# A change to a kernel

A Trainium2 kernel in raw Bass. Each change is traced through the code before it is run; then its result is given, and at the end why.

## The inputs

From the reference program:

~~~python
D_MODEL = 1024
BATCH = 1
SEQ = 256
DEPTH = 2
DEC_BATCH = 8
DEC_SEQ = 8
PAST_LEN = 2048
PAGE_SIZE = 128
SSD_HEAD_DIM = 64
SSD_WIDTH = D_MODEL
SSD_HEADS = SSD_WIDTH // SSD_HEAD_DIM
SSD_GROUPS = 2
SSD_STATE = 128
CONV_WIDTH = 4
CONV_DIM = SSD_WIDTH + 2 * SSD_GROUPS * SSD_STATE
SSD_CHUNK = 128
RET_HEADS = 4
RET_WIDTH = D_MODEL
RET_V_DIM = RET_WIDTH // RET_HEADS
RET_QK_DIM = RET_V_DIM // 2
RET_CHUNK = 128
ROPE_BASE = 10000.0
MIX_WIDTH = SSD_WIDTH + RET_WIDTH
IN_SIZES = (SSD_WIDTH, CONV_DIM, SSD_HEADS, RET_HEADS * RET_QK_DIM, RET_HEADS * RET_QK_DIM, RET_WIDTH, RET_WIDTH)
IN_DIM = SSD_WIDTH + CONV_DIM + SSD_HEADS + 2 * RET_HEADS * RET_QK_DIM + 2 * RET_WIDTH
N_MEM = 256
XA_HEADS = 4
XA_HEAD_DIM = D_MODEL // XA_HEADS
N_EGROUPS = 4
EXPERTS_PER_GROUP = 4
N_EXPERTS = N_EGROUPS * EXPERTS_PER_GROUP
TOP_K = 2
EXPERT_FF = D_MODEL // 2
RMS_EPS = 1e-6
kernel_name = 'hymba_ssd_retention_hmoe_decode_step'
~~~

The reference program's inputs, by name, type and shape:

~~~text
x_prompt: float32 [1, 256, 1024]
x_sample: float32 [8, 8, 1024]
mem_prompt: float32 [1, 256, 1024]
state_ssm: float32 [2, 8, 16, 64, 128]
state_conv: float32 [2, 8, 3, 1536]
state_ret: float32 [2, 8, 4, 128, 256]
cache_mem_k: float32 [2, 8, 256, 4, 256]
cache_mem_v: float32 [2, 8, 256, 4, 256]
norm_mix: float32 [2, 1024]
w_in: float32 [2, 1024, 5648]
conv_w: float32 [2, 4, 1536]
conv_b: float32 [2, 1536]
dt_bias: float32 [2, 16]
a_log: float32 [2, 16]
d_skip: float32 [2, 16]
ssd_gain: float32 [2, 1024]
ret_gain: float32 [2, 1024]
w_out: float32 [2, 2048, 1024]
norm_mem: float32 [2, 1024]
w_mq: float32 [2, 1024, 1024]
w_mk: float32 [2, 1024, 1024]
w_mv: float32 [2, 1024, 1024]
w_mo: float32 [2, 1024, 1024]
norm_ffn: float32 [2, 1024]
w_rg: float32 [2, 1024, 4]
b_rg: float32 [2, 4]
w_re: float32 [2, 1024, 16]
b_re: float32 [2, 16]
w_gate: float32 [2, 16, 1024, 512]
w_up: float32 [2, 16, 1024, 512]
w_down: float32 [2, 16, 512, 1024]
norm_final: float32 [1024]
~~~

## The kernel

This version passes the check below. Parts that the changes do not touch are left out, as marked.

~~~python
from contextlib import ExitStack
import numpy as np
import concourse.bass as bass
from concourse import mybir
F32 = mybir.dt.float32
ACT = mybir.ActivationFunctionType
ALU = mybir.AluOpType
AX = mybir.AxisListType
P = 128
DEPTH = 2
D = 1024
KD = D // P
SEQ = 256
DB, DS = 8, 8
NS = DB * DS
T = SEQ + NS
PAST = 2048
H, HD, G, N = 16, 64, 2, 128
CW = 4
CC = 12
RH, DK, DV = 4, 128, 256
M = 256
XH = 4
EG, EPG = 4, 4
E = 16
TOP_K = 2
FC = 4
EPS = 1e-6
CAP = 64
PAIRS = E // 2
ROPE_BASE = 10000.0
BANK = 512
TOK0 = [0, 128, 256]
TOKN = [128, 128, 64]
SLAB = KD * P
QUAD = 4 * SLAB
RING = 3
Q_V, Q_K, Q_Q, Q_XBC, Q_DT, Q_Z, Q_G = 0, 2, 3, 4, 7, 8, 10
Q_MEM = [12, 14, 17, 19]
Q_STATE = [13, 15, 16, 18]
Q_OUT = 20
Q_MQ = 24
Q_KC, Q_VC = 26, 30
Q_MO = 34
Q_MOE = 36
QUADS = Q_MOE + 3 * E
OWN = DB * (NS + DS)
REVS = QUADS // RING
assert QUADS % RING == 0 and Q_MOE % RING == 0
XW = CW - 1 + SEQ + DB * (CW - 1 + DS)
XS0 = CW - 1 + SEQ
XOUT = XW - (CW - 1)
def layout_of(sizes):
    at, n = {}, 0
    for name, size in sizes:
        at[name] = n
        n += size
    return at, n
CONSTS = [("ident", P), ("ones", P), ("half", P), ("eps", 1),
# ... lines 60 to 62 left out
CAT, CN = layout_of(CONSTS)
FIRST = CAT["rot"]
PARAMS = [("norm_mix", KD), ("norm_mem", KD), ("norm_ffn", KD), ("norm_final", KD), ("ssd_gain", KD),
          ("ret_gain", KD), ("d_skip", KD), ("conv_b", CC), ("conv_w", CC * CW), ("dt_bias", 1), ("a_log", 1),
          ("route_b", EG + E), ("route_w", KD * (EG + E))]
PAT, PN = layout_of(PARAMS)
def gammas():
    return 1.0 - 2.0 ** (-5.0 - np.arange(RH))
def constants():
    c = np.zeros((P, CN), np.float64)
    def put(name, a):
        c[:a.shape[0], CAT[name]:CAT[name] + a.shape[1]] = a
# ... lines 75 to 77 left out
    half = DK // 2
# ... lines 79 to 83 left out
    pos = np.concatenate([np.arange(SEQ), np.tile(PAST + np.arange(DS), DB)]).astype(np.float32)
    inv = (np.float32(ROPE_BASE) ** (-np.arange(half, dtype=np.float32) / np.float32(half))).astype(np.float32)
    ang = (pos[None, :] * inv[:, None]).astype(np.float32).astype(np.float64)
    put("cos", np.tile(np.cos(ang), (2, 1)))
    put("sin", np.tile(np.sin(ang), (2, 1)))
# ... lines 89 to 97 left out
    put("qdecay", np.tile(np.concatenate([np.exp((np.arange(P) + 1) * g) for g in lg])[None], (P, 1)))
    put("qdecay_s", np.tile(np.concatenate([np.exp((np.arange(NS) % DS + 1) * g) for g in lg])[None], (P, 1)))
# ... lines 100 to 104 left out
    put("restart", np.tile(start[None], (H, 1)))
    put("rank", np.tile(np.tri(EPG, EPG, -1).reshape(1, -1), (P, 1)))
    put("eps", np.full((P, 1), EPS))
    put("slots", np.tile(np.arange(1, CAP + 1.0)[None], (P, 1)))
    return c.astype(np.float32)
def build(nc, stream, params, consts, x_in, mem_in, y_out, st_out, conv_out, mk_out, mv_out):
    with ExitStack() as ctx:
        def sb(name, *shape):
            return ctx.enter_context(nc.sbuf_tensor(name, [P, *shape], F32))
        def sem(name):
            return ctx.enter_context(nc.semaphore(name))
# ... lines 116 to 121 left out
        work = sb("work", work_n)
# ... lines 123 to 140 left out
        spilt = ctx.enter_context(nc.sbuf_tensor("spilt", [P, DEPTH], mybir.dt.int32))
        psum = ctx.enter_context(nc.psum_tensor("psum", [P, 8, BANK], F32))
        def view(tensor, at, *shape):
            n = int(np.prod(shape))
            v = tensor[:, at:at + n]
            if len(shape) == 1:
                return v
            names = "abcd"[:len(shape)]
            return v.rearrange(f"p ({' '.join(names)}) -> p {' '.join(names)}",
                               **{k: s for k, s in zip(names, shape)})
# ... lines 151 to 180 left out
        xsum = view(work, 19980, 3, XH)
        chosen = view(work, 0, PAIRS, 3, 2 * CAP)
        h_tok = view(work, 3072, 3, D)
        h_packed = view(work, 6144, 2, KD, 2 * CAP)
        picked = view(work, 8192, 2, 3, 2 * CAP)
        picked_t = view(work, 8960, T)
        hidden = view(work, 9280, 4 * P)
# ... lines 188 to 196 left out
        NQ = 3 * (EG + E) // EPG
# ... lines 198 to 201 left out
        gsel = view(work, R0 + 200, 3, EG)
        sel = view(work, R0 + 220, 3, E)
        ranked = view(work, R0 + 270, 3, E)
        gates = view(work, R0 + 320, 3, E)
        gden = view(work, R0 + 370, 3)
        eden = view(work, R0 + 376, 3)
        most = view(work, R0 + 382, 1)
        spilt_gates = view(work, R0 + 400, 3, E)
        beats = view(work, R0 + 450, NQ, EPG, EPG)
        ties = view(work, R0 + 700, NQ, EPG, EPG)
        def k_(name, n, rows_=P, at=0):
            return cst[0:rows_, CAT[name] + at:CAT[name] + at + n]
# ... lines 214 to 251 left out
        s_kv = sem("s_kv")
        s_kvout = sem("s_kvout")
        s_own = sem("s_own")
        s_off = sem("s_off")
        s_offtok = sem("s_offtok")
        s_offt = sem("s_offt")
        s_otok = sem("s_otok")
        s_ott = sem("s_ott")
        s_batch = sem("s_batch")
        s_newst = sem("s_newst")
        s_store = [sem(f"s_store{i}") for i in range(2)]
        s_gated = sem("s_gated")
        s_sq6 = sem("s_sq6")
        s_pair6 = sem("s_pair6")
        s_sum6 = sem("s_sum6")
        s_rstd6 = sem("s_rstd6")
        s_mix = sem("s_mix")
        s_wout = sem("s_wout")
        s_xadd = sem("s_xadd")
        s_mem = sem("s_mem")
        s_mkv = sem("s_mkv")
        s_mkvout = sem("s_mkvout")
        s_vt = sem("s_vt")
        s_vtout = sem("s_vtout")
        s_mkstore = sem("s_mkstore")
        s_mvstore = sem("s_mvstore")
        s_qzero = sem("s_qzero")
        s_pzero = sem("s_pzero")
        s_q = sem("s_q")
        s_qout = sem("s_qout")
        s_xs = sem("s_xs")
        s_xmax = sem("s_xmax")
        s_xexp = sem("s_xexp")
        s_prob = sem("s_prob")
        s_pt = sem("s_pt")
        s_ptout = sem("s_ptout")
        s_xo = sem("s_xo")
        s_xoout = sem("s_xoout")
        s_route = sem("s_route")
        s_rv = sem("s_rv")
        s_ra = sem("s_ra")
        s_ht = sem("s_ht")
        s_htout = sem("s_htout")
        s_cnt = sem("s_cnt")
        s_chosen = sem("s_chosen")
        s_picked = sem("s_picked")
        s_pack = sem("s_pack")
        s_packout = sem("s_packout")
        s_ct = sem("s_ct")
        s_ctout = sem("s_ctout")
        s_gu = sem("s_gu")
        s_sg = sem("s_sg")
        s_hid = sem("s_hid")
        s_hidt = sem("s_hidt")
        s_hidtout = sem("s_hidtout")
        s_down = sem("s_down")
        s_y0 = sem("s_y0")
        s_y1 = sem("s_y1")
        s_spread = sem("s_spread")
        s_added = sem("s_added")
        s_spilt = sem("s_spilt")
        d_start = sem("d_start")
        d_loaded = sem("d_loaded")
        d_gt = sem("d_gt")
        d_grow = sem("d_grow")
        d_orow = sem("d_orow")
        d_gb = sem("d_gb")
        d_gbout = sem("d_gbout")
        d_gate = sem("d_gate")
        d_up = sem("d_up")
        d_sg = sem("d_sg")
        d_hid = sem("d_hid")
        d_down = sem("d_down")
        d_added = sem("d_added")
        d_end = sem("d_end")
        s_tstore = sem("s_tstore")
        s_ystore = sem("s_ystore")
        block = ctx.enter_context(nc.Block())
        NNORM = 3
        SUM_BANK = [0, 7, 7]
        gam = gammas()
        def quad(eng, L, q):
            eng.wait_ge(loaded[q % RING], 16 * (L * REVS + q // RING + 1))
            return ring[:, q % RING, :]
        def tok(t):
            return slice(TOK0[t], TOK0[t] + TOKN[t])
        def turned_by(L, i):
            return L * (10 - i % 2) + i // 2 + 1
        def own_blocks(a):
            return a.rearrange("p (b j) -> p b j", b=DB)[:, :, 0:DS]
        def heads_of(t):
            hb = BANK // TOKN[t]
            return hb, H // hb
# ... lines 345 to 372 left out
        def _(pe):
            riding = []
            def free(q):
                riding.append(freed[q % RING])
            def first(ins):
                for sm in riding:
                    ins.then_inc(sm, 1)
                riding.clear()
                return ins
            def sums_of_squares(L, k):
                done = (L * NNORM + k) * KD
                if k == 0:
                    for j in range(KD):
                        pe.wait_ge(s_sq, done + j + 1)
                        mm = pe.matmul(psum[:, SUM_BANK[k], 0:T], ones, h[:, j, :], start=(j == 0), stop=(j == KD - 1))
                else:
                    pe.wait_ge(s_acc, (L * 2 + k) * (KD - 2))
                    pe.matmul(psum[:, SUM_BANK[k], 0:T], ones, rstd[:], start=True, stop=False)
                    pe.wait_ge(s_sq, done + KD)
                    mm = pe.matmul(psum[:, SUM_BANK[k], 0:T], ones, squares[:, 1, :], start=False, stop=True)
                mm.then_inc(s_sum, 1)
            def products(out, w, base, step, rhs, norm=None):
                for j in range(KD):
                    if norm is not None:
                        pe.wait_ge(s_h, norm * KD + j + 1)
                    a = base + j * step
                    mm = pe.matmul(out, w[:, a:a + P], rhs[:, j, :], start=(j == 0), stop=(j == KD - 1))
                    if j == 0:
                        first(mm)
                return mm
            def transposes(outs_ins):
                for o, i in outs_ins:
                    mm = pe.transpose(o, i, ident[0:i.shape[0], 0:i.shape[0]])
                return mm
# ... lines 407 to 410 left out
                def project(q0, chunks, banks=4, fresh=False):
                    nonlocal n_proj
                    for c in chunks:
                        w = quad(pe, L, q0 + c // 4)
                        if n_proj >= 4:
                            pe.wait_ge(s_evac, L * 45 + n_proj + 1 - banks)
                        products(psum[:, n_proj % banks, 0:T], w, (c % 4) * SLAB, P, h,
                                 L * NNORM if fresh and c == 0 else None).then_inc(s_proj, 1)
                        n_proj += 1
                        if c % 4 == 3:
                            free(q0 + c // 4)
# ... lines 422 to 445 left out
                def turn(group, n):
                    nonlocal nt
                    if nt >= 4:
                        pe.wait_ge(s_tout[nt % 2], turned_by(L, nt - 4))
                    b = 4 + nt % 4
                    transposes([(psum[0:n, b, i * P:(i + 1) * P], src) for i, src in enumerate(group)])\
                        .then_inc(s_t, 1)
                    nt += 1
# ... lines 454 to 475 left out
                def scores_cb(t):
                    n = TOKN[t]
                    for g in range(G):
                        mm = pe.matmul(psum[0:n, 4, g * P:g * P + n], xbc[:, 8 + g, tok(t)], xbc[:, 10 + g, tok(t)],
                                       start=True, stop=True)
                    mm.then_inc(s_cb, 1)
                def broadcast(step):
                    if step in (0, 4, 8):
                        scores_cb(step // 4)
                    pe.wait_ge(s_rows, L * 10 + step + 1)
                    if step >= 2:
                        pe.wait_ge(s_exp, L * 10 + step - 1)
                    pe.matmul(psum[:, (5, 7)[step % 2], 0:BANK], ones[0:H, :], rows[0:H, :], start=True, stop=True)\
                        .then_inc(s_bc, 1)
# ... lines 490 to 493 left out
                def project_memory(chunks):
                    nonlocal n_mem
                    for _ in range(chunks):
                        c = n_mem
                        w = quad(pe, L, Q_MEM[c // 4])
                        if c >= 2:
                            pe.wait_ge(s_mkvout, L * 16 + c)
                        out = psum[:, c, 0:M] if c < 2 else psum[:, 4, M:2 * M]
                        products(out, w, (c % 4) * SLAB, P, mem).then_inc(s_mkv, 1)
                        n_mem += 1
                        if c % 4 == 3:
                            free(Q_MEM[c // 4])
                def chunk_states(t):
                    pe.wait_ge(s_xdec, L * 3 + t + 1)
                    for g in range(G):
                        mm = pe.matmul(psum[:, 2 + g, 0:BANK], b_tok[:, t, g * N:(g + 1) * N],
                                       x_tok[:, t, g * BANK:(g + 1) * BANK], start=True, stop=True)
                    mm.then_inc(s_cs, 1)
                def retention_scores(t):
                    n = TOKN[t]
                    for r in range(RH):
                        mm = pe.matmul(psum[0:n, 5, r * n:(r + 1) * n], kq[:, r, tok(t)], kq[:, RH + r, tok(t)],
                                       start=True, stop=True)
                    mm.then_inc(s_score, 1)
# ... lines 518 to 758 left out
            def moe(L):
                def turn_h(i):
                    t, half = i % 3, i // 3
                    if i >= 2:
                        pe.wait_ge(s_htout, L * 6 + i - 1)
                    transposes([(psum[0:TOKN[t], i % 2, c * P:(c + 1) * P], h[:, 4 * half + c, tok(t)])
                                for c in range(4)]).then_inc(s_ht, 1)
                for j in range(KD):
                    pe.wait_ge(s_h, (L * NNORM + 2) * KD + j + 1)
                    a = PAT["route_w"] + j * (EG + E)
                    for t in range(3):
                        mm = pe.matmul(psum[0:TOKN[t], 6, t * 32:t * 32 + EG + E], h[:, j, tok(t)],
                                       par[:, L, a:a + EG + E], start=(t + j == 0), stop=(j == KD - 1),
                                       skip_group_check=True)
                        if t + j == 0:
                            first(mm)
                mm.then_inc(s_route, 1)
                for i in range(3):
                    turn_h(i)
                pe.wait_ge(s_rv, 2 * L + 1)
                for t in range(3):
                    n = TOKN[t]
                    o = psum[:, 5, t * E:(t + 1) * E]
                    for tt in range(t):
                        pe.matmul(o, ones, sel[:, tt, :], start=(tt == 0), stop=False)
                    pe.matmul(o, k_("causal", P, n), sel[0:n, t, :], start=(t == 0), stop=True)
                for t in range(3):
                    n = TOKN[t]
                    mm = pe.matmul(psum[:, 5, 3 * E:4 * E], ones[0:n, :], sel[0:n, t, :], start=(t == 0), stop=(t == 2))
                mm.then_inc(s_cnt, 1)
                for i in range(3, 6):
                    turn_h(i)
                def pack(p, half):
                    n_p = L * PAIRS + p
                    if half == 0:
                        pe.wait_ge(s_chosen, n_p + 1)
                    if p > 0:
                        pe.wait_ge(s_packout, 2 * (n_p - 1) + half + 1)
                    for i in range(4):
                        j = 4 * half + i
                        for t in range(3):
                            n = TOKN[t]
                            mm = pe.matmul(psum[:, 4 + half, i * P:(i + 1) * P], h_tok[0:n, t, j * P:(j + 1) * P],
                                           chosen[0:n, p, t, :], start=(t == 0), stop=(t == 2))
                            if i + t == 0:
                                first(mm)
                    mm.then_inc(s_pack, 1)
                def gate_up(p, m):
                    q = Q_MOE + 6 * p + m
                    w = quad(pe, L, q)
                    for kk in range(2):
                        k = 2 * m + kk
                        for up in range(2):
                            for ab in range(2):
                                a = (2 * kk + ab) * D + up * BANK
                                mm = pe.matmul(psum[ab * CAP:(ab + 1) * CAP, up, :],
                                               h_packed[:, p % 2, k, ab * CAP:(ab + 1) * CAP], w[:, a:a + BANK],
                                               start=(k == 0), stop=(k == KD - 1))
                                if kk + up + ab == 0:
                                    first(mm)
                    if m == 3:
                        mm.then_inc(s_gu, 1)
                        free(q)
                    else:
                        mm.then_inc(freed[q % RING], 1)
                def down(p, m):
                    q = Q_MOE + 6 * p + 4 + m
                    w = quad(pe, L, q)
                    for ff in range(2):
                        f = 2 * m + ff
                        for half in range(2):
                            for ab in range(2):
                                a = (2 * ff + ab) * D + half * BANK
                                mm = pe.matmul(psum[ab * CAP:(ab + 1) * CAP, 2 + half, :],
                                               hidden_t[:, f, ab * CAP:(ab + 1) * CAP], w[:, a:a + BANK],
                                               start=(f == 0), stop=(f == FC - 1))
                                if ff + half + ab == 0:
                                    first(mm)
                            if f == FC - 1:
                                mm.then_inc(s_down, 1)
                    if m == 0:
                        mm.then_inc(freed[q % RING], 1)
                    elif p < PAIRS - 1:
                        free(q)
                    else:
                        pe.drain().then_inc(freed[q % RING], 1)
                def spread(p, js):
                    n_p = L * PAIRS + p
                    for j in js:
                        if j == 0:
                            pe.wait_ge(s_ctout, n_p + 1)
                            pe.wait_ge(s_y0, n_p + 1)
                        if j == 4:
                            pe.wait_ge(s_y1, n_p + 1)
                        if j >= 2:
                            pe.wait_ge(s_added, n_p * KD + j - 1)
                        pe.matmul(psum[:, 6 + j % 2, 0:T], y_pair[:, j * P:(j + 1) * P], picked_t,
                                  start=True, stop=True).then_inc(s_spread, 1)
                pe.wait_ge(s_htout, (L + 1) * 6)
                pack(0, 0)
                pack(0, 1)
                for p in range(PAIRS):
                    n_p = L * PAIRS + p
                    pe.wait_ge(s_packout, 2 * (n_p + 1))
                    if p > 0:
                        pe.wait_ge(s_sg, n_p)
                        pe.wait_ge(s_hid, n_p)
                    for m in range(4):
                        gate_up(p, m)
                        if m < 2 and p > 0:
                            spread(p - 1, range(4 * m, 4 * m + 4))
                        if m >= 2 and p + 1 < PAIRS:
                            pack(p + 1, m - 2)
                    pe.wait_ge(s_hid, n_p + 1)
                    if p > 0:
                        pe.wait_ge(s_added, n_p * KD)
                    first(transposes([(psum[:, 6, 0:P], hidden[:, 0:P])]))
                    transposes([(psum[:, 6, f * P:(f + 1) * P], hidden[:, f * P:(f + 1) * P])
                                for f in range(1, FC)]).then_inc(s_hidt, 1)
                    pe.wait_ge(s_picked, n_p + 1)
                    transposes([(psum[:, 7, TOK0[t]:TOK0[t] + TOKN[t]], picked[0:TOKN[t], p % 2, t, :])
                                for t in range(3)]).then_inc(s_ct, 1)
                    pe.wait_ge(s_hidtout, n_p + 1)
                    if p > 0:
                        pe.wait_ge(s_y0, n_p)
                        pe.wait_ge(s_y1, n_p)
                    for m in range(2):
                        down(p, m)
                spread(PAIRS - 1, range(KD))
                pe.wait_ge(s_spilt, L + 1)
                with pe.If(pe.value_load(spilt[0:1, L:L + 1], min_val=0, max_val=1) > 0):
                    dense(L)
                with pe.Else():
                    for sm, n in ((d_gt, 1), (d_gb, E), (d_gate, E * FC), (d_up, E * FC), (d_down, E * KD)):
                        pe.sem_inc(sm, n)
                sums_of_squares(L + 1, 0)
            def dense(L):
                pe.wait_ge(d_start, L * (E + 1) + 1)
                for t in range(3):
                    mm = pe.transpose(psum[0:E, 5, TOK0[t]:TOK0[t] + TOKN[t]],
                                      spilt_gates[0:TOKN[t], t, :], ident[0:TOKN[t], 0:TOKN[t]])
                mm.then_inc(d_gt, 1)
                for e in range(E):
                    pe.wait_ge(d_orow, L * E + e + 1)
                    if e >= 2:
                        pe.wait_ge(d_gbout, L * E + e - 1)
                    pe.matmul(psum[:, 6 + e % 2, 0:T], ones[0:E, :], one_row[0:E, e % 2, :],
                              start=True, stop=True).then_inc(d_gb, 1)
                pe.wait_ge(d_gbout, (L + 1) * E)
                with pe.Fori(0, E) as e:
                    seen = (L * E + e) * FC
                    pe.wait_ge(d_loaded, (L * E + e + 1) * 96)
                    for f in range(FC):
                        if f >= 2:
                            pe.wait_ge(d_sg, seen + f - 1)
                        for j in range(KD):
                            a = (j % 4) * D + f * P
                            mm = pe.matmul(psum[:, f % 2, 0:T], all_w[:, j // 4, a:a + P], h[:, j, :],
                                           start=(j == 0), stop=(j == KD - 1))
                        mm.then_inc(d_gate, 1)
                        if f >= 2:
                            pe.wait_ge(d_hid, seen + f - 1)
# ... lines 921 to 939 left out
        def _(act):
            def square(L, k, j):
                if k == 0:
                    dst = h[:, j, :]
                else:
                    dst = squares[:, j % 2, :]
                    if j >= 2:
                        act.wait_ge(s_acc, (L * 2 + k - 1) * (KD - 2) + max(1, j - 2))
                act.activation(dst, x[:, j, :], ACT.Square, scale=D ** -0.5).then_inc(s_sq, 1)
                if j == KD - 2:
                    warm()
            def warm():
                act.activation(table[0:1, 0:1], k_("eps", 1, 1), ACT.Ln)
            def inverse_rms(L, k):
                act.wait_ge(s_sum, L * NNORM + k + 1)
                act.activation(rstd[:], psum[:, SUM_BANK[k], 0:T], ACT.Ln, bias=k_("eps", 1))
                act.drain()
                act.activation(rstd[:], rstd[:], ACT.Exp, scale=-0.5).then_inc(s_rstd, 1)
            def mixer(L):
# ... lines 959 to 964 left out
                def memory(chunks):
                    nonlocal n_mem
                    for _ in range(chunks):
                        c = n_mem
                        act.wait_ge(s_mkv, L * 16 + c + 1)
                        dst = k_mem[:, c, :] if c < KD else vt_mem[:, c - KD, :]
                        src = psum[:, c, 0:M] if c < 2 else psum[:, 4, M:2 * M]
                        act.activation(dst, src, ACT.Copy).then_inc(s_mkvout, 1)
                        n_mem += 1
                nt = 0
                def evac(dst, func=ACT.Copy, rows_=P, banks=4):
                    nonlocal n_evac
                    act.wait_ge(s_proj, L * 45 + n_evac + 1)
                    act.activation(dst, psum[0:rows_, n_evac % banks, 0:T], func).then_inc(s_evac, 1)
                    n_evac += 1
                def turned(dst, n, width):
                    nonlocal nt
                    if nt < 9 or nt % 2 == 0:
                        act.wait_ge(s_t, L * 19 + nt + 1)
                        act.activation(dst, psum[0:n, 4 + nt % 4, 0:width], ACT.Copy).then_inc(s_tout[nt % 2], 1)
                    nt += 1
                for c in range(8):
# ... lines 987 to 989 left out
                for c in range(CC):
                    act.wait_ge(s_proj, L * 45 + n_evac + 1)
                    b = n_evac % 4
                    act.activation(raw[:, c, CW - 1:XS0], psum[:, b, 0:SEQ], ACT.Copy)
                    act.activation(raw[:, c, XS0:XW].rearrange("p (b j) -> p b j", b=DB)[:, :, CW - 1:],
                                   psum[:, b, SEQ:T].rearrange("p (b j) -> p b j", b=DB), ACT.Copy)\
                        .then_inc(s_evac, 1)
                    n_evac += 1
# ... lines 998 to 1029 left out
                for i, dst in enumerate((dt_tok, acum_tok)):
                    act.activation(dst[:, 0:2, :], psum[:, b, 3 * i * H:(3 * i + 2) * H]
                                   .rearrange("p (t h) -> p t h", t=2), ACT.Copy)
                    act.activation(dst[0:NS, 2, :], psum[0:NS, b, (3 * i + 2) * H:(3 * i + 3) * H], ACT.Copy)
                act.drain().then_inc(s_tout[nt % 2], 1)
                nt += 1
                act.wait_ge(s_raw_free, L + 1)
                for step in range(10):
# ... lines 1038 to 1051 left out
                    if step == 4:
                        act.wait_ge(s_cs, L * 2 + 1)
                        act.activation(states_out[:, 0, 0:1024].rearrange("p (a b) -> p a b", a=2),
                                       psum[:, 2:4, :], ACT.Copy).then_inc(s_csout, 1)
                    if i < banks - 1:
                        continue
# ... lines 1058 to 1065 left out
                for t in range(3):
                    memory(1)
                    if t < 2:
                        act.wait_ge(s_o, L * 2 + t + 1)
                        act.activation(kq[:, :, tok(t)].rearrange("p (a b) t -> p a b t", a=2),
                                       psum[:, 2:4, :].rearrange("p a (b t) -> p a b t", b=4), ACT.Copy)\
                            .then_inc(s_oout, 1)
                    if t == 0:
                        act.wait_ge(s_kv, L * 2 + 1)
                        act.activation(states_out[:, 0, 1024:2048].rearrange("p (a b) -> p a b", a=2),
                                       psum[:, 0:2, :], ACT.Copy).then_inc(s_kvout, 1)
                memory(5)
                act.activation(gate[:], gate[:], ACT.Silu)
                warm()
                act.wait_ge(s_batch, (L + 1) * DB)
                act.activation(kq[:, :, tok(2)], psum[:, 7, :].rearrange("p (c t) -> p c t", c=KD), ACT.Copy)
                memory(1)
                act.wait_ge(s_gated, L * 2 + 1)
# ... lines 1084 to 1105 left out
            def attention(L):
                for i in range(4):
                    act.wait_ge(s_vt, L * 4 + i + 1)
                    act.activation(v_mem[:, i // 2, (i % 2) * BANK:(i % 2 + 1) * BANK], psum[:, 4 + i % 2, :],
                                   ACT.Copy).then_inc(s_vtout, 1)
                act.wait_ge(s_qzero, L + 1)
                for c in range(KD):
                    act.wait_ge(s_q, L * KD + c + 1)
                    act.activation(q_p[:, c, :], psum[:, c % 4, 0:SEQ], ACT.Copy)
                    act.activation(own_blocks(q_own[:, c, :]),
                                   psum[:, c % 4, SEQ:T].rearrange("p (b j) -> p b j", b=DB), ACT.Copy)\
                        .then_inc(s_qout, 1)
                def exps(t):
                    n = TOKN[t]
                    act.wait_ge(s_xmax, L * 3 + t + 1)
                    for r in range(XH):
                        b = 2 * t + r // 2
                        act.activation(prob[0:n, t, r, :], psum[0:n, b, (r % 2) * M:(r % 2 + 1) * M], ACT.Exp,
                                       bias=xmax[0:n, t, r:r + 1], scale=1.0 / 16, accum_out=xsum[0:n, t, r:r + 1])
                    act.drain().then_inc(s_xexp, 1)
# ... lines 1126 to 1128 left out
                def probs(t):
                    nonlocal np_
                    for half in range(2):
                        act.wait_ge(s_pt, L * 6 + np_ + 1)
                        src = psum[:, 6 + np_ % 2, :]
                        if t < 2:
                            act.activation(prob_t[:, 2 * half:2 * half + 2, :, tok(t)],
                                           src.rearrange("p (r c t) -> p r c t", r=2, c=2), ACT.Copy)\
                                .then_inc(s_ptout, 1)
                        else:
                            for i in range(4):
                                ins = act.activation(own_blocks(prob_own[:, 2 * half + i // 2, i % 2, :]),
                                                     src[:, i * P:i * P + NS].rearrange("p (b j) -> p b j", b=DB),
                                                     ACT.Copy)
                            ins.then_inc(s_ptout, 1)
                        np_ += 1
                probs(0)
                probs(1)
                exps(2)
                for j in range(KD):
                    act.wait_ge(s_xo, L * 9 + j + 1)
                    act.activation(h[:, j, 0:SEQ], psum[:, j % 4, 0:SEQ], ACT.Copy).then_inc(s_xoout, 1)
                    if j == 3:
                        act.wait_ge(s_pzero, L + 1)
                        probs(2)
                act.wait_ge(s_xo, (L + 1) * 9)
                act.activation(o_tok[0:NS, :].rearrange("p (a b) -> p a b", a=2), psum[0:NS, 4:6, :], ACT.Copy)\
                    .then_inc(s_otok, 1)
                act.wait_ge(s_ott, L + 1)
                act.activation(h[:, :, SEQ:T], psum[:, 6, :].rearrange("p (c t) -> p c t", c=KD), ACT.Copy)\
                    .then_inc(s_xoout, 1)
                for j in range(KD):
                    act.wait_ge(s_xadd, L * 16 + KD + j + 1)
                    square(L, 2, j)
                inverse_rms(L, 2)
            def moe(L):
                for i in range(6):
                    t, half = i % 3, i // 3
                    act.wait_ge(s_ht, L * 6 + i + 1)
                    act.activation(h_tok[0:TOKN[t], t, half * BANK:(half + 1) * BANK],
                                   psum[0:TOKN[t], i % 2, :], ACT.Copy).then_inc(s_htout, 1)
                act.wait_ge(s_rv, 2 * L + 2)
                act.activation(expd, expd, ACT.Exp)
                act.drain().then_inc(s_ra, 1)
                def packed(p):
                    n_p = L * PAIRS + p
                    if p >= 2:
                        act.wait_ge(s_gu, n_p - 1)
                    for half in range(2):
                        act.wait_ge(s_pack, 2 * n_p + half + 1)
                        act.activation(h_packed[:, p % 2, 4 * half:4 * half + 4, :],
                                       psum[:, 4 + half, :].rearrange("p (j c) -> p j c", j=4), ACT.Copy)\
                            .then_inc(s_packout, 1)
                packed(0)
                for p in range(PAIRS):
                    n_p = L * PAIRS + p
                    if p + 1 < PAIRS:
                        packed(p + 1)
                    act.wait_ge(s_gu, n_p + 1)
                    act.activation(hidden, psum[:, 0, :], ACT.Silu).then_inc(s_sg, 1)
                    act.wait_ge(s_hidt, n_p + 1)
                    act.activation(hidden_t, psum[:, 6, :].rearrange("p (f c) -> p f c", f=FC), ACT.Copy)\
                        .then_inc(s_hidtout, 1)
                    act.wait_ge(s_down, 2 * n_p + 1)
                    act.activation(y_pair[:, 0:BANK], psum[:, 2, :], ACT.Copy).then_inc(s_y0, 1)
                act.wait_ge(s_spilt, L + 1)
                with act.If(act.value_load(spilt[0:1, L:L + 1], min_val=0, max_val=1) > 0):
                    act.wait_ge(d_gt, L + 1)
                    act.activation(gate_row[0:E, :], psum[0:E, 5, 0:T], ACT.Copy).then_inc(d_grow, 1)
                    for e in range(E):
                        act.wait_ge(d_gb, L * E + e + 1)
                        act.activation(all_gates[:, e, :], psum[:, 6 + e % 2, 0:T], ACT.Copy).then_inc(d_gbout, 1)
                    with act.Fori(0, E) as e:
                        for f in range(FC):
                            act.wait_ge(d_gate, (L * E + e) * FC + f + 1)
                            if f >= 2:
                                act.wait_ge(d_hid, (L * E + e) * FC + f - 1)
                            act.activation(all_silu[:, f % 2, :], psum[:, f % 2, 0:T], ACT.Silu).then_inc(d_sg, 1)
                    act.wait_ge(d_end, L + 1)
                with act.Else():
                    for sm, n in ((d_grow, 1), (d_gbout, E), (d_sg, E * FC)):
                        act.sem_inc(sm, n)
                for j in range(KD):
                    act.wait_ge(s_added, (L * PAIRS + PAIRS - 1) * KD + j + 1)
                    square(L + 1, 0, j)
            act.wait_ge(s_const, 48)
            for L in range(DEPTH):
                mixer(L)
                attention(L)
                moe(L)
            inverse_rms(DEPTH, 0)
        @block.vector
        def _(dve):
            def normed(L, k, gain, dst=h):
                dve.wait_ge(s_rstd, L * NNORM + k + 1)
                for j in range(KD):
                    a = PAT[gain] + j
                    ins = dve.scalar_tensor_tensor(out=dst[:, j, :], in0=x[:, j, :], scalar=par[:, min(L, 1), a:a + 1],
                                                   in1=rstd[:], op0=ALU.mult, op1=ALU.mult)
                    ins.then_inc(s_h, 1)
            def add_to_x(L, k):
                for j in range(KD):
                    dve.wait_ge(s_wout, (L * 2 + k - 1) * KD + j + 1)
                    dve.tensor_tensor(x[:, j, :], x[:, j, :], psum[:, j % 4, 0:T], ALU.add).then_inc(s_xadd, 1)
                    if j >= 2:
                        dve.wait_ge(s_sq, (L * NNORM + k) * KD + j)
                        dve.drain()
                        so_far = squares[:, 0, :] if j == 2 else rstd[:]
                        dve.tensor_tensor(rstd[:], so_far, squares[:, (j - 1) % 2, :], ALU.add).then_inc(s_acc, 1)
            def mixer(L):
# ... lines 1239 to 1258 left out
                dve.drain()
                dve.scalar_tensor_tensor(out=d[1], in0=d[0], scalar=-1.0, in1=d[0], op0=ALU.mult, op1=ALU.max)
                dve.drain().then_inc(s_dtv, 1)
                dve.wait_ge(s_dta, L * 2 + 1)
# ... lines 1263 to 1265 left out
                dve.reciprocal(d[5], d[3])
                dve.tensor_scalar(d[3], d[3], -1.0, 1e-30, ALU.add, ALU.max)
                dve.drain()
                dve.reciprocal(d[3], d[3])
# ... lines 1270 to 1273 left out
                dve.drain()
                dve.tensor_tensor(d[4], d[4], d[5], ALU.max)
                dve.drain()
                dve.scalar_tensor_tensor(out=dt_row[0:H, :], in0=d[0], scalar=0.0, in1=d[4], op0=ALU.max, op1=ALU.add)
                dve.drain()
                dve.tensor_scalar(d[1], dt_row[0:H, :], keep[0:H, 0:1], -1.0, ALU.mult, ALU.mult)
# ... lines 1280 to 1313 left out
                def head_rows_of(step):
                    t, i = min(step // 4, 2), step - 4 * min(step // 4, 2)
                    hb, n = heads_of(t)[0], TOKN[t]
                    dve.tensor_tensor(rows[0:H, :].rearrange("p (h l) -> p h l", h=hb),
                                      acum_row[0:H, tok(t)].unsqueeze(1).broadcast_to([H, hb, n]),
                                      ident[0:H, i * hb:(i + 1) * hb].unsqueeze(2).broadcast_to([H, hb, n]), ALU.mult)\
                        .then_inc(s_rows, 1)
                def add_skip(step):
                    t, i = min(step // 4, 2), step - 4 * min(step // 4, 2)
                    hb, n = heads_of(t)[0], TOKN[t]
                    dve.wait_ge(s_y, L * 10 + step + 1)
                    for c in range(hb // 2):
                        ch = i * hb // 2 + c
                        a = PAT["d_skip"] + ch
                        ins = dve.scalar_tensor_tensor(out=xbc[:, ch, tok(t)], in0=xbc[:, ch, tok(t)],
                                                       scalar=par[:, L, a:a + 1], in1=psum[:, 6, c * n:(c + 1) * n],
                                                       op0=ALU.mult, op1=ALU.add)
                    ins.then_inc(s_yout, 1)
# ... lines 1332 to 1348 left out
                def times_dt(t):
                    n = TOKN[t]
                    xt = x_tok[0:n, t, :].rearrange("p (h d) -> p h d", h=H)
                    dve.tensor_tensor(xt, xt, dt_tok[0:n, t, :].unsqueeze(2).broadcast_to([n, H, HD]), ALU.mult)
# ... lines 1353 to 1491 left out
                dve.wait_ge(s_rstd6, L * 2 + 2)
                for c in range(KD):
                    a = PAT["ret_gain"] + c
                    dve.scalar_tensor_tensor(out=kq[:, c, :], in0=kq[:, c, :], scalar=par[:, L, a:a + 1],
                                             in1=rstd6[:, 2 + c // 2, :], op0=ALU.mult, op1=ALU.mult)
                dve.drain()
                dve.tensor_tensor(kq[:], kq[:], gate[:], ALU.mult).then_inc(s_mix, 1)
                add_to_x(L, 1)
            def attention(L):
                normed(L, 1, "norm_mem")
                def maxima(t):
                    n = TOKN[t]
                    dve.wait_ge(s_xs, L * 3 + t + 1)
                    dve.tensor_reduce(xmax[0:n, t, :],
                                      psum[0:n, 2 * t:2 * t + 2, :].rearrange("p a (b m) -> p a b m", b=2),
                                      AX.X, ALU.max)
                    dve.drain()
                    dve.tensor_scalar(xmax[0:n, t, :], xmax[0:n, t, :], -1.0 / 16, None, ALU.mult).then_inc(s_xmax, 1)
                def probabilities(t):
                    n = TOKN[t]
                    dve.wait_ge(s_xexp, L * 3 + t + 1)
                    dve.reciprocal(xsum[0:n, t, :], xsum[0:n, t, :])
                    dve.drain()
                    dve.tensor_tensor(prob[0:n, t], prob[0:n, t],
                                      xsum[0:n, t, :].unsqueeze(2).broadcast_to([n, XH, M]), ALU.mult)\
                        .then_inc(s_prob, 1)
                for t in range(2):
                    maxima(t)
                for t in range(2):
                    probabilities(t)
                maxima(2)
                probabilities(2)
                add_to_x(L, 2)
            def moe(L):
                for i in range(2):
                    dve.wait_ge(s_store[i], 16 * (5 - i) * (L + 1))
                dve.wait_ge(s_tstore, 16 * (L + 1))
                dve.wait_ge(s_mkstore, 16 * (L + 1))
                dve.wait_ge(s_mvstore, 16 * (L + 1))
                normed(L, 2, "norm_ffn")
                dve.memset(logits[:], 0.0)
                dve.drain()
                dve.wait_ge(s_route, L + 1)
                a = PAT["route_b"]
                tl = logits.rearrange("p (t q) e -> p t (q e)", t=3)
                for t in range(3):
                    n = TOKN[t]
                    dve.tensor_tensor(tl[0:n, t, :], psum[0:n, 6, t * 32:t * 32 + EG + E],
                                      par[0:n, L, a:a + EG + E], ALU.add)
                dve.drain()
                mine = logits.unsqueeze(3).broadcast_to([P, NQ, EPG, EPG])
                other = logits.unsqueeze(2).broadcast_to([P, NQ, EPG, EPG])
                dve.tensor_tensor(ties, other, mine, ALU.is_equal)
                dve.tensor_tensor(beats, other, mine, ALU.is_gt)
                dve.drain()
                dve.tensor_tensor(ties, ties, k_("rank", EPG * EPG).rearrange("p (i j) -> p i j", i=EPG)
                                  .unsqueeze(1).broadcast_to([P, NQ, EPG, EPG]), ALU.mult)
                dve.drain()
                dve.tensor_tensor(beats, beats, ties, ALU.add)
                dve.drain()
                dve.tensor_reduce(place, beats, AX.X, ALU.add)
                dve.drain()
                tp = place.rearrange("p (t q) e -> p t (q e)", t=3)
                dve.tensor_scalar(gsel, tp[:, :, 0:EG], 0.5, None, ALU.is_lt)
                dve.drain()
                sel4 = sel.rearrange("p t (g e) -> p t g e", g=EG)
                dve.scalar_tensor_tensor(out=sel4, in0=tp[:, :, EG:].rearrange("p t (g e) -> p t g e", g=EG),
                                         scalar=TOP_K - 0.5, in1=gsel.unsqueeze(3).broadcast_to([P, 3, EG, EPG]),
                                         op0=ALU.is_lt, op1=ALU.mult)
                dve.drain().then_inc(s_rv, 1)
                dve.tensor_reduce(qmax, logits, AX.X, ALU.max)
                dve.drain()
                dve.tensor_tensor(expd, logits, qmax.unsqueeze(2).broadcast_to([P, NQ, EPG]), ALU.subtract)
                dve.drain().then_inc(s_rv, 1)
                dve.wait_ge(s_cnt, L + 1)
                dve.tensor_tensor(ranked, sel, psum[:, 5, 0:3 * E].rearrange("p (t e) -> p t e", t=3), ALU.mult)
                dve.tensor_reduce(most, psum[:, 5, 3 * E:4 * E], AX.X, ALU.max)
                dve.drain()
                def choose(p):
                    dve.tensor_tensor(chosen[:, p].rearrange("p t (a c) -> p t a c", a=2),
                                      k_("slots", CAP).unsqueeze(1).unsqueeze(1).broadcast_to([P, 3, 2, CAP]),
                                      ranked[:, :, 2 * p:2 * p + 2].unsqueeze(3).broadcast_to([P, 3, 2, CAP]),
                                      ALU.is_equal).then_inc(s_chosen, 1)
                def added(p):
                    for j in range(KD):
                        dve.wait_ge(s_spread, (L * PAIRS + p) * KD + j + 1)
                        dve.tensor_tensor(x[:, j, :], x[:, j, :], psum[:, 6 + j % 2, 0:T], ALU.add)\
                            .then_inc(s_added, 1)
                def pick(p):
                    if p >= 2:
                        dve.wait_ge(s_ct, L * PAIRS + p - 1)
                    dve.tensor_tensor(picked[:, p % 2].rearrange("p t (a c) -> p t a c", a=2),
                                      chosen[:, p].rearrange("p t (a c) -> p t a c", a=2),
                                      gates[:, :, 2 * p:2 * p + 2].unsqueeze(3).broadcast_to([P, 3, 2, CAP]),
                                      ALU.mult).then_inc(s_picked, 1)
                choose(0)
                dve.tensor_scalar(spilt[:, L:L + 1], most, float(CAP), None, ALU.is_gt)
                dve.drain().then_inc(s_spilt, 1)
                choose(1)
                dve.wait_ge(s_ra, L + 1)
                te = expd.rearrange("p (t q) e -> p t (q e)", t=3)
                dve.tensor_reduce(gden, te[:, :, 0:EG], AX.X, ALU.add)
                dve.tensor_tensor(gates, te[:, :, EG:], sel, ALU.mult)
                dve.drain()
                dve.tensor_reduce(eden, gates, AX.X, ALU.add)
                dve.drain()
                dve.tensor_tensor(eden, eden, gden, ALU.mult)
                dve.drain()
                dve.reciprocal(eden, eden)
                dve.drain()
                dve.tensor_tensor(gates, gates, eden.unsqueeze(2).broadcast_to([P, 3, E]), ALU.mult)
                dve.drain()
                dve.scalar_tensor_tensor(out=spilt_gates, in0=ranked, scalar=float(CAP), in1=gates,
                                         op0=ALU.is_gt, op1=ALU.mult)
                pick(0)
                for p in range(2, PAIRS):
                    choose(p)
                for p in range(PAIRS):
                    n_p = L * PAIRS + p
                    if p > 0:
                        added(p - 1)
                    dve.wait_ge(s_gu, n_p + 1)
                    dve.wait_ge(s_sg, n_p + 1)
                    dve.tensor_tensor(hidden, hidden, psum[:, 1, :], ALU.mult).then_inc(s_hid, 1)
                    if p + 1 < PAIRS:
                        pick(p + 1)
                    dve.wait_ge(s_ct, n_p + 1)
                    dve.tensor_copy(picked_t, psum[:, 7, 0:T]).then_inc(s_ctout, 1)
                    dve.wait_ge(s_down, 2 * n_p + 2)
                    dve.tensor_copy(y_pair[:, BANK:], psum[:, 3, :]).then_inc(s_y1, 1)
                added(PAIRS - 1)
                with dve.If(dve.value_load(spilt[0:1, L:L + 1], min_val=0, max_val=1) > 0):
                    dve.drain().then_inc(d_start, 1)
                    dve.wait_ge(d_grow, L + 1)
                    for e in range(E):
                        if e >= 2:
                            dve.wait_ge(d_gb, L * E + e - 1)
                        dve.tensor_scalar(one_row[0:E, e % 2, :], gate_row[0:E, :], ident[0:E, e:e + 1], None,
                                          ALU.mult).then_inc(d_orow, 1)
                    with dve.Fori(0, E) as e:
                        seen = (L * E + e) * FC
                        for f in range(FC):
                            dve.wait_ge(d_up, seen + f + 1)
                            dve.wait_ge(d_sg, seen + f + 1)
                            sg = all_silu[:, f % 2, :]
                            dve.tensor_tensor(sg, sg, psum[:, 2 + f % 2, 0:T], ALU.mult)
                            dve.drain()
                            dve.tensor_tensor(all_hidden[:, f, :], sg, all_gates[:, e, :], ALU.mult)\
# ... lines 1640 to 1685 left out
def kernel(x_prompt, x_sample, mem_prompt, state_ssm, state_conv, state_ret, cache_mem_k, cache_mem_v,
# ... lines 1687 to 1692 left out
    def features(a):
        a = f(a)
        return np.moveaxis(a.reshape(*a.shape[:-2], a.shape[-2] // P, P, a.shape[-1]), -3, -2)
    def slabs(w):
        k, c = w.shape
        return w.reshape(k // P, P, c // P, P).transpose(2, 1, 0, 3)
    def quads(w):
        w = w.reshape(w.shape[0], P, -1)
        per = QUAD // w.shape[2]
        return w.reshape(-1, per, P, w.shape[2]).transpose(0, 2, 1, 3).reshape(-1, P, QUAD)
# ... lines 1703 to 1708 left out
    for l in range(DEPTH):
# ... lines 1710 to 1725 left out
        st[Q_VC:Q_VC + 4] = vc.reshape(4, 2, P, 2048).transpose(0, 2, 1, 3).reshape(4, P, QUAD)
        gu = np.concatenate([w_gate[l], w_up[l]], 2).reshape(PAIRS, 2, 4, 2, P, D)
        wd = w_down[l].reshape(PAIRS, 2, 2, 2, P, D)
        both = [a.transpose(0, 2, 4, 3, 1, 5).reshape(PAIRS, -1, P, QUAD) for a in (gu, wd)]
        st[Q_MOE:] = np.concatenate(both, 1).reshape(-1, P, QUAD)
    params = np.zeros((DEPTH, P, PN), np.float32)
    def put(name, l, a):
        params[l, :a.shape[0], PAT[name]:PAT[name] + a.shape[1]] = a
    for l in range(DEPTH):
# ... lines 1735 to 1743 left out
        put("route_b", l, np.tile(np.concatenate([f(b_rg)[l], f(b_re)[l]])[None], (P, 1)))
# ... lines 1745 to 1757 left out
    aps = [nc.dram_tensor(n, a.shape, F32, kind="ExternalInput").ap() for n, a in ins.items()]
    aps += [nc.dram_tensor(n, s, F32, kind="ExternalOutput").ap() for n, s in outs.items()]
# ... lines 1760 to 1767 left out
    def memory(a):
        return np.asarray(a).transpose(0, 3, 2, 1).reshape(DEPTH, 1, M, XH, DV)
# ... lines 1770 to 1773 left out
~~~

## The check

Each version is built for the chip and then run in the instruction-level simulator with its race detector on. The run must end, and the outputs must be finite and agree with the reference within bounds. A version can fail by a data race, a semaphore race, a deadlock, NaN or inf, wrong values, a read of memory that it has not written, or a refusal by the build. The simulator fills memory that was never written with NaN and refuses most reads of bytes that still belong to an earlier tile.

## Change 1, to the kernel above

~~~diff
--- before.py
+++ after.py
@@ -290,6 +290,7 @@
         s_route = sem("s_route")
         s_rv = sem("s_rv")
         s_ra = sem("s_ra")
+        s_pad = sem("s_pad")
         s_ht = sem("s_ht")
         s_htout = sem("s_htout")
         s_cnt = sem("s_cnt")
@@ -797,9 +798,8 @@
                     for i in range(4):
                         j = 4 * half + i
                         for t in range(3):
-                            n = TOKN[t]
-                            mm = pe.matmul(psum[:, 4 + half, i * P:(i + 1) * P], h_tok[0:n, t, j * P:(j + 1) * P],
-                                           chosen[0:n, p, t, :], start=(t == 0), stop=(t == 2))
+                            mm = pe.matmul(psum[:, 4 + half, i * P:(i + 1) * P], h_tok[:, t, j * P:(j + 1) * P],
+                                           chosen[:, p, t, :], start=(t == 0), stop=(t == 2))
                             if i + t == 0:
                                 first(mm)
                     mm.then_inc(s_pack, 1)
@@ -855,6 +855,7 @@
                         pe.matmul(psum[:, 6 + j % 2, 0:T], y_pair[:, j * P:(j + 1) * P], picked_t,
                                   start=True, stop=True).then_inc(s_spread, 1)
                 pe.wait_ge(s_htout, (L + 1) * 6)
+                pe.wait_ge(s_pad, L + 1)
                 pack(0, 0)
                 pack(0, 1)
                 for p in range(PAIRS):
@@ -876,7 +877,7 @@
                     transposes([(psum[:, 6, f * P:(f + 1) * P], hidden[:, f * P:(f + 1) * P])
                                 for f in range(1, FC)]).then_inc(s_hidt, 1)
                     pe.wait_ge(s_picked, n_p + 1)
-                    transposes([(psum[:, 7, TOK0[t]:TOK0[t] + TOKN[t]], picked[0:TOKN[t], p % 2, t, :])
+                    transposes([(psum[:, 7, t * P:(t + 1) * P], picked[:, p % 2, t, :])
                                 for t in range(3)]).then_inc(s_ct, 1)
                     pe.wait_ge(s_hidtout, n_p + 1)
                     if p > 0:
@@ -1170,22 +1171,24 @@
                 act.wait_ge(s_rv, 2 * L + 2)
                 act.activation(expd, expd, ACT.Exp)
                 act.drain().then_inc(s_ra, 1)
-                def packed(p):
+                def packed(p, half):
                     n_p = L * PAIRS + p
                     if p >= 2:
                         act.wait_ge(s_gu, n_p - 1)
-                    for half in range(2):
-                        act.wait_ge(s_pack, 2 * n_p + half + 1)
-                        act.activation(h_packed[:, p % 2, 4 * half:4 * half + 4, :],
-                                       psum[:, 4 + half, :].rearrange("p (j c) -> p j c", j=4), ACT.Copy)\
-                            .then_inc(s_packout, 1)
-                packed(0)
+                    act.wait_ge(s_pack, 2 * n_p + half + 1)
+                    act.activation(h_packed[:, p % 2, 4 * half:4 * half + 4, :],
+                                   psum[:, 4 + half, :].rearrange("p (j c) -> p j c", j=4), ACT.Copy)\
+                        .then_inc(s_packout, 1)
+                packed(0, 0)
+                packed(0, 1)
                 for p in range(PAIRS):
                     n_p = L * PAIRS + p
                     if p + 1 < PAIRS:
-                        packed(p + 1)
+                        packed(p + 1, 0)
                     act.wait_ge(s_gu, n_p + 1)
                     act.activation(hidden, psum[:, 0, :], ACT.Silu).then_inc(s_sg, 1)
+                    if p + 1 < PAIRS:
+                        packed(p + 1, 1)
                     act.wait_ge(s_hidt, n_p + 1)
                     act.activation(hidden_t, psum[:, 6, :].rearrange("p (f c) -> p f c", f=FC), ACT.Copy)\
                         .then_inc(s_hidtout, 1)
@@ -1530,6 +1533,7 @@
                 dve.wait_ge(s_mvstore, 16 * (L + 1))
                 normed(L, 2, "norm_ffn")
                 dve.memset(logits[:], 0.0)
+                dve.memset(h_tok[NS:P, 2, :], 0.0).then_inc(s_pad, 1)
                 dve.drain()
                 dve.wait_ge(s_route, L + 1)
                 a = PAT["route_b"]
@@ -1558,6 +1562,8 @@
                 dve.scalar_tensor_tensor(out=sel4, in0=tp[:, :, EG:].rearrange("p t (g e) -> p t g e", g=EG),
                                          scalar=TOP_K - 0.5, in1=gsel.unsqueeze(3).broadcast_to([P, 3, EG, EPG]),
                                          op0=ALU.is_lt, op1=ALU.mult)
+                dve.drain()
+                dve.memset(sel[NS:P, 2, :], 0.0)
                 dve.drain().then_inc(s_rv, 1)
                 dve.tensor_reduce(qmax, logits, AX.X, ALU.max)
                 dve.drain()
~~~

### Trace

1. Hunks in order.
   - A new semaphore `s_pad`.
   - PE `pack`: `h_tok[0:n, t, ...]` and `chosen[0:n, p, t, :]` become all 128 partitions for each t, into PSUM banks 4 and 5.
   - PE adds `pe.wait_ge(s_pad, L + 1)` before `pack(0, 0)`.
   - PE transposes of `picked` use all partitions, output `psum[:, 7, t * P:(t + 1) * P]`.
   - ACT `packed(p)` is split into `packed(p, half)`. Half 1 of pair p+1 moves to after the Silu of pair p.
   - DVE adds a memset of `h_tok[NS:P, 2, :]` with `s_pad` +1.
   - DVE adds a drain and a memset of `sel[NS:P, 2, :]` to 0.0 before the first `s_rv` increment.

2. `s_pad`: one increment per layer, wait values 1 and 2, one waiter and one incrementer. The memset sits after `normed` and before `dve.wait_ge(s_route, L + 1)`, and nothing before it on DVE depends on `pack`. No cycle arises here.

3. Does the `h_tok` memset collide with other users of `work` columns 3072 to 6143? It covers partitions 64 to 127 of the t = 2 block. ACT writes `h_tok[0:TOKN[t], t, ...]` with TOKN[2] = 64, so partitions 0 to 63; the bytes are disjoint. Earlier users of `work` in attention are partly left out, but the memset follows `normed(L, 2, ...)`, which waits for `s_rstd`. That increment comes from ACT after all its squares, which need all of `add_to_x(L, 2)`, hence PE's output projections. The store waits stand before it too. The start partition 64 is a quadrant boundary. The access looks ordered on the printed lines.

4. Padding rows of `chosen`. `chosen` is `slots == ranked`, and `ranked = sel * psum[:, 5, 0:3 * E]`. Is PSUM defined on partitions 64 to 127 for t = 2? The matmuls use `k_("causal", P, n)`, which is 128 columns over n rows, so the output has 128 partitions; `ones` gives 128 as well. The counts are finite, and `sel` is 0 in these rows, so `ranked` is 0. `slots` run 1 to 64, so no slot equals 0 and `chosen` is 0. With `h_tok` zeroed, the pack sums gain 0 * 0 terms. Pack is numerically right.

5. The `sel` memset and its order. `scalar_tensor_tensor` writes `sel4`, then `dve.drain()`, then the memset, then `dve.drain().then_inc(s_rv, 1)`. PE reads `sel` only after `s_rv` reaches 2L+1, and only in `sel[0:n, t, :]` or complete tiles 0 and 1. Both drains separate the writes. The order is sound.

6. ACT split, first trip p = 0. ACT runs `packed(0, 0)`, `packed(0, 1)`, then `packed(1, 0)`, which waits s_pack = 3; PE issues `pack(1, 0)` after `gate_up(0, 2)`. PE then runs `gate_up(0, 3)`, giving s_gu = 1, and `pack(1, 1)`, giving s_pack = 4. ACT meets s_gu >= 1, does Silu, then meets s_pack >= 4. PE's `pack(1, 1)` waits s_packout >= 2, already given. PE waits s_hid >= 1, which needs the Silu and the DVE multiply, neither of which waits for `packed(1, 1)`.
   Middle trip p = 3: `packed(4, 0)` waits s_gu >= 3 and s_pack >= 9; `packed(4, 1)` waits s_pack >= 10 after s_gu >= 4. `pack(4, 1)` waits s_packout >= 8, given at trip 2's `packed(3, 1)`. Last trip p = 7 has no packed call. PE's next trip waits s_packout >= 2 * (n_p + 1), met by both halves in order. No deadlock.

7. Does `packed(p + 1, 1)` overwrite slot (p+1) % 2 while `gate_up(p - 1)` still reads it? s_gu >= n_p is implied by the s_gu >= n_p + 1 wait for Silu. That is closed by `act.wait_ge(s_gu, n_p + 1)`.

8. `picked` rows 64 to 127, t = 2. `pick` multiplies `chosen` by `gates`. What are `gates` there? `dve.memset(logits[:], 0.0)` leaves logits at 0 in those rows, since the bias add covers `tl[0:n, t, :]` only. So qmax = 0, expd = exp(0) = 1, and gden = 4 from four group entries.
   Then `dve.tensor_tensor(gates, te[:, :, EG:], sel, ALU.mult)` gives 1 * 0 = 0 for all 16 experts. `dve.tensor_reduce(eden, gates, ...)` gives 0. `eden * gden` = 0 * 4 = 0.

9. Next comes `dve.reciprocal(eden, eden)` over all 128 partitions, with eden[64:128, 2] = 0. That is 1/0, an inf. No clamp stands between. Then `gates * eden` is 0 * inf = NaN for 64 rows of 16 experts.
   Was this so before? Without the memset, zero logits tie; the `rank` table breaks ties, so one group and two experts are selected, giving eden = 2 and 2 * 4 = 8, reciprocal 0.125. The earlier code was finite in the padding rows, so the inf is new.

10. Where the NaN goes. `spilt_gates` in these rows is 0 * NaN = NaN, but `dense` reads `spilt_gates[0:TOKN[t], t, :]` only. `picked[64:128, p % 2, 2, :]` = 0 * NaN = NaN for each pair. The widened transpose now reads those rows: `picked[:, p % 2, t, :]` with `ident[0:128, 0:128]`, into bank 7 columns 256 to 383. Pure movement puts NaN in columns 320 to 383, which `dve.tensor_copy(picked_t, psum[:, 7, 0:T])` with T = 320 leaves out. The Trainium skill describes the transpose as `in.T @ identity`; under real products NaN * 0 would spoil columns 256 to 319 too, and with them x for the sample tokens. Which holds does not matter for the inf and NaN already made on DVE.

11. Remaining check: the bank 7 output ends at column 384 of 512, legal. `spread(p - 1)` reads and writes of bank 7 are finished by `pe.wait_ge(s_added, n_p * KD)` before these transposes, unchanged. `s_ct` and `s_ctout` counts are unchanged.

12. Weighing. Synchronisation, bounds and shapes close on the printed lines. The certain fault is the zeroed `sel` padding reaching an unclamped reciprocal: inf in eden, then NaN in gates and in `picked`, on every schedule and in layer 0 already. It is met before any output could be compared. The forecast is a failure by NaN or inf; the remaining chance of passing is that neither the intermediate inf nor the transpose's NaN is noticed and the transpose only moves data.

Verdict before the run: it produces NaN or inf (chance of passing: 6 in 100).

### Result

The version produced NaN or inf.

~~~text
NonfiniteError: work has 1024 nonfinite elements, 16.666666666666664%
~~~

## Trying a fix

Step 9 found it. `gates` has 128 * 3 * 16 = 6144 elements, and 64 padding rows of 16 experts are the message's 1024, or 16.67 per cent, in `work`. The zeroed `sel` makes `eden` 0; the repair must keep its reciprocal finite.

~~~diff
--- before.py
+++ after.py
@@ -1602,5 +1602,5 @@
                 dve.tensor_reduce(eden, gates, AX.X, ALU.add)
                 dve.drain()
-                dve.tensor_tensor(eden, eden, gden, ALU.mult)
+                dve.scalar_tensor_tensor(out=eden, in0=eden, scalar=1e-30, in1=gden, op0=ALU.max, op1=ALU.mult)
                 dve.drain()
                 dve.reciprocal(eden, eden)
~~~

Padding rows now give 1e-30 * 4 and a reciprocal near 2.5e29, so `gates`, `spilt_gates` and `picked` become 0 there. In real rows the selected exponentials sum to about 1 or more, so the floor leaves them unchanged. No semaphore, drain or buffer is added. The remaining risk is a fault hidden behind the first, such as an ordering conflict between the `h_tok` memset and a left-out user of `work`. Chance of passing: 91 in 100.

The patched version passed the check.

The pass confirms that the floor under `eden` removes the nonfinite values, and that the widened `pack`, the split `packed` and both memsets are accepted together; no run tested any of them alone, and the patched version was not run on a chip. The patch cures the fault: padding gates become 0 and real rows keep their values. It adds no ordering and gives up no part of the change.

## Why change 1 failed

The rule is arithmetic that the code states: a reciprocal is finite only if its denominator is nonzero in every row it covers, and `dve.reciprocal(eden, eden)` covers the padding rows too. Before the change, the choices that `rank` makes among tied logits left two experts selected in each padding row, which kept the denominator at 8.

Harm on a chip is unclear. The NaN reaches `picked`. If the transpose only moves data, it stays in columns 320 to 383, which `psum[:, 7, 0:T]` drops; if it multiplies, as the Trainium skill's `out = in.T @ identity` reads, it spoils other columns.

The trace in hindsight. Steps 8 and 9 decided it, and both hold. The message's count fits the `gates`-shaped operands of the multiply, not the reciprocal's own output of 64 infinities; it does not tell the NaN written to `gates` from the broadcast read of the inf in `eden`, and step 12 names both. The result leaves open step 10's doubt about NaN in the transpose, because the run stopped earlier. The patched version does not have that second risk, since its padding rows are finite. Step 3 leaned partly on left-out attention lines; the patched version, which alters only the `eden` line, shows that the checker accepts the memset's order.

To carry over. When a change zeroes a selection or mask in padding rows, follow the zeros through every later sum into a reciprocal, and check whether the old nonzero padding was what kept that denominator away from 0.
